# A change to a kernel

A Trainium2 kernel in raw Bass. Each change is traced through the code before it is run; then its result is given, and at the end why.

## The inputs

From the reference program:

~~~python
D_MODEL = 1024
BATCH = 1
SEQ = 512
DEPTH = 2
N_MEM = 256
N_EVEN = (DEPTH + 1) // 2
N_ODD = DEPTH // 2
ALPHA = (2.0 * DEPTH) ** 0.25
BETA = (8.0 * DEPTH) ** -0.25
LN_EPS = 1e-5
NEG = -1e30
POOL_WIDTH = D_MODEL // 2
POOL_WINDOWS = (2, 4, 8, 16)
POOL_GROUP = POOL_WIDTH // len(POOL_WINDOWS)
NSA_HEADS = 8
NSA_KV_HEADS = 2
NSA_HEAD_DIM = (D_MODEL // 2) // NSA_HEADS
NSA_GROUP = NSA_HEADS // NSA_KV_HEADS
CMP_BLOCK = 32
CMP_STRIDE = 16
SEL_BLOCK = 64
SEL_COUNT = 16
WINDOW = 512
Q_BLOCK = 128
N_BRANCH = 3
FORCE_SCORE = 1e4
ROPE_THETA = 500000.0
ROT_DIM = NSA_HEAD_DIM // 4
Q_WIDTH = NSA_HEADS * NSA_HEAD_DIM
KV_WIDTH = NSA_KV_HEADS * NSA_HEAD_DIM
GATE_WIDTH = NSA_HEADS * N_BRANCH
EVEN_SPLITS = (POOL_WIDTH, Q_WIDTH, GATE_WIDTH) + (KV_WIDTH,) * (2 * N_BRANCH)
EVEN_IN_WIDTH = sum(EVEN_SPLITS)
RNN_WIDTH = 1280
RNN_BLOCKS = 10
RNN_BLOCK_W = RNN_WIDTH // RNN_BLOCKS
CONV_WIDTH = 4
LRU_C = 8.0
X_HEADS = 4
X_HEAD_DIM = D_MODEL // X_HEADS
~~~

The reference program's inputs, by name, type and shape:

~~~text
x: float32 [1, 512, 1024]
mem: float32 [1, 256, 1024]
positions: int32 [1, 512]
e_w_in: float32 [1, 1024, 1816]
e_pool_w: float32 [1, 4, 128, 128]
e_pool_scale: float32 [1, 512]
e_cmp_pos_k: float32 [1, 32, 64]
e_cmp_pos_v: float32 [1, 32, 64]
e_cmp_wk: float32 [1, 2048, 64]
e_cmp_wv: float32 [1, 2048, 64]
e_w_out: float32 [1, 1024, 1024]
o_w_in: float32 [1, 1024, 2560]
o_conv_w: float32 [1, 4, 1280]
o_conv_b: float32 [1, 1280]
o_wa: float32 [1, 10, 128, 128]
o_ba: float32 [1, 1280]
o_wx: float32 [1, 10, 128, 128]
o_bx: float32 [1, 1280]
o_lambda: float32 [1, 1280]
o_w_out: float32 [1, 1280, 1024]
x_wq: float32 [2, 1024, 1024]
x_wkv: float32 [2, 1024, 2048]
x_wo: float32 [2, 1024, 1024]
f_w_up: float32 [2, 1024, 5632]
f_w_down: float32 [2, 2816, 1024]
ln_g: float32 [2, 3, 1024]
ln_b: float32 [2, 3, 1024]
~~~

## The kernel

This version passes the check below. Parts that the changes do not touch are left out, as marked.

~~~python
from contextlib import ExitStack
import numpy as np
import concourse.bass as bass
from concourse import mybir
F32 = mybir.dt.float32
F32R = mybir.dt.float32r
BF16 = mybir.dt.bfloat16
I32 = mybir.dt.int32
ALU = mybir.AluOpType
ACT = mybir.ActivationFunctionType
AX = mybir.AxisListType
P = 128
D = 1024
KT = D // P
SEQ = 512
TT = SEQ // P
MEM = 256
MT = MEM // P
# ... lines 19 to 23 left out
HEADS, KV_HEADS, HD = 8, 2, 64
GROUP = HEADS // KV_HEADS
GATES = HEADS * 3
CMP_BLOCK, CMP_STRIDE = 32, 16
NCMP = (SEQ - CMP_BLOCK) // CMP_STRIDE + 1
# ... lines 29 to 38 left out
BANK = 512
# ... lines 40 to 65 left out
        c[:, C_PINV + g * PAD:C_PINV + (g + 1) * PAD] = 1.0 / np.minimum(np.arange(PAD) + 1, w)
    c[:, C_INVF:C_INVF + HALF] = np.float32(500000.0) ** (-np.arange(HALF, dtype=np.float32) * np.float32(2.0) / np.float32(ROT))
    for t in range(TT):
        ends = np.arange(32) * CMP_STRIDE + CMP_BLOCK - 1
        tok = t * P + np.arange(P)
        c[:, C_CMASK + t * 32:C_CMASK + (t + 1) * 32] = np.where(ends[None, :] <= tok[:, None], 0.0, NEG)
        c[:, C_ROWOK + t] = tok >= CMP_BLOCK - 1
    return c
# ... lines 74 to 80 stand in the diff
        groups = [(f"ln{l}{i}_0", 0, 4, 4), (f"ln{l}{i}_1", 0, 4, 4)]
        return groups + [f for f in fillers if f]
    for l in range(DEPTH):
        if l:
            g += [("oin0", KT, 4, 0), ("oin1", KT, 4, 0), ("ra0", 0, 4, 0), ("ia0", 0, 4, 0)]
            g += [("oin2", KT, 4, 0), ("ra1", 0, 4, 0), ("ia1", 0, 4, 0)]
            g += [("oin3", KT, 4, 0), ("ra2", 0, 4, 0), ("oin4", KT, 4, 0)]
            g += [("oout0", RT, 0, 4), ("oout1", RT, 0, 4)]
            g += norm(1, 0)
        else:
            g += norm(0, 0, (("v0_0", KT, 2, 0), ("v0_1", KT, 2, 0)))
        g += [(f"q{l}_0", KT, 4, 4), (f"q{l}_1", KT, 4, 4)]
        g += [(f"xo{l}_0", 0, 4, 4), (f"xo{l}_1", 0, 4, 4)]
        g += [(f"wo{l}_0", KT, 0, 4), (f"wo{l}_1", KT, 0, 4)]
        g += norm(l, 1) if l else norm(0, 1, (("k1_0", KT, 4, 0), ("k1_1", KT, 4, 0)))
        g += [(f"up{l}_{n}", KT, 2, 2) for n in range(FT // 2)]
        g += [(f"dn{l}_0", FT, 0, 4), (f"dn{l}_1", FT, 0, 4)]
        if l == 0:
            g += norm(0, 2, (("v1_0", KT, 2, 0), ("v1_1", KT, 2, 0)))
    return g
PLAN = plan_groups()
INDEX = {name: i for i, (name, _, _, _) in enumerate(PLAN)}
CHUNK0 = {name: sum(k for _, k, _, _ in PLAN[:i]) for name, i in INDEX.items()}
ACT_BEFORE = {name: sum(a for _, _, a, _ in PLAN[:i]) for name, i in INDEX.items()}
DVE_BEFORE = {name: sum(v for _, _, _, v in PLAN[:i]) for name, i in INDEX.items()}
ACT_AFTER = {name: ACT_BEFORE[name] + PLAN[i][2] for name, i in INDEX.items()}
DVE_AFTER = {name: DVE_BEFORE[name] + PLAN[i][3] for name, i in INDEX.items()}
RG_SETS = [(6, 4, "oin0", 0), (2, 4, "oin1", 0), (0, 2, "oin2", 2)]
GATE_SETS = [(8, 2, "oin2"), (4, 4, "oin3"), (0, 4, "oin4")]
Y_ORDER = [first + j for first, tiles, _ in GATE_SETS for j in range(tiles)]
HELD = 8
# ... lines 112 to 116 left out
BRANCHES = ("sel", "win", "cmp")
UNIT_HEADS = [8, 4, 2, 2]
UNITS = [u for qb in range(TT) for u in
         [(qb, "cmp", 0, HEADS)] + [(qb, b, hh, UNIT_HEADS[qb]) for b in ("sel", "win")
                                    for hh in range(0, HEADS, UNIT_HEADS[qb])]]
GATE_OF = {"cmp": 0, "sel": 1, "win": 2}
def unit_width(u):
    return 32 if UNITS[u][1] == "cmp" else (UNITS[u][0] + 1) * P
def unit_blocks(u):
    qb, b, _, heads = UNITS[u]
    return [(kb, r) for kb in range(1 if b == "cmp" else qb + 1) for r in range(heads)]
assert all(4 < len(unit_blocks(u)) <= 8 for u in range(len(UNITS)))
def hybrid_trunk(nc, a, out):
    ctx = ExitStack()
    with ctx:
# ... lines 132 to 139 left out
        x_res, _ = place("x_res", [P, TT, D], F32)
        fm_hi, o_fm = place("fm_hi", [P, KT, SEQ], F32R)
        fm_lo, _ = place("fm_lo", [P, KT, SEQ], F32R)
        w_raw, _ = place("w_raw", [P, RING, COLS], F32)
        w_hi, _ = place("w_hi", [P, RING, COLS], F32R)
        w_lo, _ = place("w_lo", [P, RING, COLS], F32R)
        k_mem, o_k = place("k_mem", [P, KT, MEM], F32)
        v_mem, o_v = place("v_mem", [P, MT, D], F32)
        consts, _ = place("consts", [P, C_END], F32)
        chan, _ = place("chan", [P, V_END], F32)
        ident_b, _ = place("ident_b", [P, P], BF16)
        causal_b, _ = place("causal_b", [P, P], BF16)
        cmask_b, _ = place("cmask_b", [P, TT, 32], BF16)
        stats, _ = place("stats", [P, TT, 2, 6], F32)
        mv, _ = place("mv", [P, TT, 2], F32)
        lnc, _ = place("lnc", [P, 4, TT], F32)
        negmax, _ = place("negmax", [P, 2, HEADS], F32)
        rowsum, _ = place("rowsum", [P, 2, HEADS], F32)
        weight, _ = place("weight", [P, 2, HEADS], F32)
        gates, _ = place("gates", [P, TT, GATES], F32)
        kcT, _ = place("kcT", [P, KV_HEADS, NCMP], F32)
        vc_tok, _ = place("vc_tok", [NCMP, KV_HEADS * HD], F32)
        trig, _ = place("trig", [P, 2, TT + 1, HALF], F32)
        lru_c, _ = place("lru_c", [P, 3, RT], F32)
        cur[0] += 64
        ln_g, o_ln = place("ln_g", [P, D], F32)
        ln_b, _ = place("ln_b", [P, D], F32)
# ... lines 167 to 169 left out
        mem_hi, _ = place("mem_hi", [P, KT, MEM], F32R)
        mem_lo, _ = place("mem_lo", [P, KT, MEM], F32R)
        G = cur[0]
# ... lines 173 to 176 left out
        o_tok = at("o_tok", [P, TT, 512], F32, G)
        o_tmp = at("o_tmp", [P, HEADS * HD], F32, G + 8192)
        kc_tok = at("kc_tok", [NCMP, KV_HEADS, HD], F32, G + 12288)
        kc_dup = at("kc_dup", [NCMP, KV_HEADS, 2, HD], F32, G + 12800)
        kc_tmp = at("kc_tmp", [NCMP, 3, KV_HEADS * HALF], F32, G + 13824)
# ... lines 182 to 184 left out
        kT_hi = at("kT_hi", [P, 2, KV_HEADS, SEQ], F32R, G + 40960)
        kT_lo = at("kT_lo", [P, 2, KV_HEADS, SEQ], F32R, G + 49152)
# ... lines 187 to 189 left out
        kdup = at("kdup", [P, 2, TT, KV_HEADS, 2, HD], F32, G + 57344)
# ... lines 191 to 204 left out
        q_hi = at("q_hi", [P, KT, SEQ], F32R, G)
        q_lo = at("q_lo", [P, KT, SEQ], F32R, G + 16384)
        pxT_hi = at("pxT_hi", [P, X_HEADS // 2, 2 * MT, SEQ], F32R, G + 32768)
        pxT_lo = at("pxT_lo", [P, X_HEADS // 2, 2 * MT, SEQ], F32R, G + 49152)
        px = at("px", [P, TT, 2, MEM], F32, G + 65536)
        k_hi = at("k_hi", [P, KT, MEM], F32R, G + 73728)
        k_lo = at("k_lo", [P, KT, MEM], F32R, o_k)
# ... lines 212 to 232 left out
        held = {name: at(f"held_{name}", [P, HELD, 2, COLS], F32R, m0 if name == "oout1" else G + 32768)
                for name in BEFORE_NORM if name[:2] != "dn"}
        ps = ctx.enter_context(nc.psum_tensor("ps", [P, 8, BANK], F32))
        def sem(name):
            return ctx.enter_context(nc.semaphore(name))
        w_landed = [sem(f"w_landed{i}") for i in range(RING)]
        s_x = [sem(f"s_x{t}") for t in range(TT)]
        s_ident, tokens_turned = sem("s_ident"), sem("tokens_turned")
        s_consts, s_mem, s_rows, s_pos = sem("s_consts"), sem("s_mem"), sem("s_rows"), sem("s_pos")
        s_cmpw, s_poolw, s_lnp = sem("s_cmpw"), sem("s_poolw"), sem("s_lnp")
        s_wgates, s_posb, s_out = sem("s_wgates"), sem("s_posb"), sem("s_out")
        w_rounded, w_split, w_used = sem("w_rounded"), sem("w_split"), sem("w_used")
        tile_filled = sem("tile_filled")
        filled, evac_a, evac_d = sem("filled"), sem("evac_a"), sem("evac_d")
        a_chain, d_chain = sem("a_chain"), sem("d_chain")
# ... lines 248 to 253 stand in the diff
        kv_hi_ready, kv_ready = sem("kv_hi_ready"), sem("kv_ready")
        x_scored, x_maxed, x_exped, x_scaled = sem("x_scored"), sem("x_maxed"), sem("x_exped"), sem("x_scaled")
        x_turned, x_rounded, x_split = sem("x_turned"), sem("x_rounded"), sem("x_split")
        q_bank_filled = sem("q_bank_filled")
        ln_var, ln_sd, x_ready = sem("ln_var"), sem("ln_sd"), sem("x_ready")
        tile_turned = sem("tile_turned")
        g_hi_ready, g_ready = sem("g_hi_ready"), sem("g_ready")
        sp_ready, sp_exp, lru_ready = sem("sp_ready"), sem("sp_exp"), sem("lru_ready")
        x_tapped = sem("x_tapped")
        conv_ready, decay_ready, m2_ready, mult_ready = sem("conv_ready"), sem("decay_ready"), sem("m2_ready"), sem("mult_ready")
        h_ready, y_full, y_hi_ready, y_ready = sem("h_ready"), sem("y_full"), sem("y_hi_ready"), sem("y_ready")
        block = ctx.enter_context(nc.Block())
        ident = consts[:, C_ID:C_ID + P]
        def chunk_sources():
            def rows(w, k, cols, n):
                return [(w[k * P:(k + 1) * P, cols:cols + n], 0, n)]
            for name, steps, _, _ in PLAN:
                for k in range(steps):
# ... lines 272 to 274 left out
                    elif name == "ein2":
                        yield rows(a["e_w_in"][0], k, E_KS, 512)
                    elif name == "ein3":
                        yield rows(a["e_w_in"][0], k, E_GATE, GATES + 256)
                    elif name[:4] == "eout":
                        yield rows(a["e_w_out"][0], k, 512 * int(name[4]), 512)
                    elif name[:4] == "oout":
                        yield rows(a["o_w_out"][0], Y_ORDER[k], 512 * int(name[4]), 512)
                    elif name[:3] == "oin":
                        yield rows(a["o_w_in"][0], k, OIN_COL[int(name[3])], 512)
                    elif kind[0] == "k":
                        yield rows(a["x_wkv"][int(kind[1])], k, 512 * n, 512)
                    elif kind[0] == "v":
                        yield rows(a["x_wkv"][int(kind[1])], k, D + 512 * n, 512)
                    elif kind[0] == "q":
                        yield rows(a["x_wq"][int(kind[1])], k, 512 * n, 512)
                    elif kind[:2] == "wo":
                        yield rows(a["x_wo"][int(kind[2])], k, 512 * n, 512)
                    elif kind[:2] == "dn":
# ... lines 294 to 305 left out
        WIDTH = [sum(n for _, _, n in pieces) for pieces in CHUNKS]
        HELD_OF = {CHUNK0[name] + PLAN[INDEX[name]][1] - HELD + i: (name, i) for name in BEFORE_NORM for i in range(HELD)}
# ... lines 308 to 314 left out
        def used_before(c):
            if c in HELD_OF:
                name, i = HELD_OF[c]
                return CHUNK0[name] + i + 1 if name[:2] == "dn" else 0
            earlier = [e for e in range(max(0, c - RING - HELD), c) if e not in HELD_OF and e % RING == c % RING]
            return earlier[-1] + 1 if earlier else 0
        UP_FIRST = 3
        UP_PAIRS = (FT // 2 - UP_FIRST) // 2
        PAIR_CHUNKS, PAIR_EVACS, PAIR_TILES = 2 * KT, 4, 4
        PAIR_LANDS = PAIR_CHUNKS // RING * 32
# ... lines 325 to 331 stand in the diff
        @block.sync
        def _(sp):
            sp.dma_start(consts[:, C_ID:C_ID + P], a["consts"][:, C_ID:C_ID + P]).then_inc(s_ident, 16)
            def weights(first, last):
                for c in range(first, last):
                    if c >= RING:
                        sp.wait_ge(w_split, c - RING + 1)
                    for src, o, n in CHUNKS[c]:
                        sp.dma_start(w_raw[:, c % RING, o:o + n], src).then_inc(w_landed[c % RING], 16)
            def up_weights(l):
                weights(CHUNK0[f"up{l}_1"], CHUNK0[f"up{l}_{UP_FIRST}"])
                w = a["f_w_up"][l]
                with sp.Fori(0, UP_PAIRS) as m:
                    for i in range(PAIR_CHUNKS):
                        c, k, col = CHUNK0[f"up{l}_{UP_FIRST}"] + i, i % KT, 256 * (UP_FIRST + i // KT)
# ... lines 347 to 357 left out
            weights(0, 1)
            tokens(2)
            weights(1, 2)
            tokens(3)
            weights(2, RING)
# ... lines 363 to 365 left out
            sp.dma_start(pos_i[0:NCMP, TT:TT + 1],
                         a["positions"][0, CMP_BLOCK - 1:SEQ].rearrange("(n o) -> n o", o=1)[::CMP_STRIDE, :],
                         allow_slow_non_contiguous=True).then_inc(s_pos, 16)
            weights(RING, KT)
            sp.dma_start(mem_tok[:, :, :], a["mem"][0].rearrange("(t p) d -> p t d", p=P)).then_inc(s_mem, 16)
            pieces = [(cmp_w[half * HD:(half + 1) * HD, n, :, :], a[name][0].rearrange("(l d) e -> d l e", d=HD), s_cmpw)
                      for half in (0, 1) for n, name in enumerate(("e_cmp_wk", "e_cmp_wv"))]
            pieces.append((pool_w[:, :, :], a["e_pool_w"][0].rearrange("g c d -> c g d"), s_poolw))
            done = KT
            for i, (dst, src, signal) in enumerate(pieces):
# ... lines 376 to 384 stand in the diff
            sp.wait_ge(x_ready, TT * 2)
            ln_params(0, 2)
            up_weights(0)
            weights(CHUNK0["dn0_0"], CHUNK0["oin1"])
            sp.wait_ge(x_ready, TT * 3)
            sp.dma_start(w_gates[:, 0, :, :], a["o_wa"][0].rearrange("h i j -> i h j")).then_inc(s_wgates, 16)
            sp.dma_start(w_gates[:, 1, :, :], a["o_wx"][0].rearrange("h i j -> i h j")).then_inc(s_wgates, 16)
            sp.dma_start(posb[:, :], a["positions"][0].partition_broadcast(P)).then_inc(s_posb, 16)
            weights(CHUNK0["oin1"], CHUNK0["oout0"])
            sp.wait_ge(filled, TURNED["ra2"])
            ln_params(1, 0)
            weights(CHUNK0["oout0"], CHUNK0["q1_1"])
            sp.wait_ge(x_ready, TT * 4)
            ln_params(1, 1)
            weights(CHUNK0["q1_1"], CHUNK0["up1_1"])
# ... lines 400 to 402 left out
            weights(CHUNK0["dn1_0"], len(CHUNKS))
# ... lines 404 to 408 left out
        def group_filled(eng, name):
            if PLAN[INDEX[name]][1]:
                eng.wait_ge(w_used, CHUNK0[name] + PLAN[INDEX[name]][1])
            else:
                eng.wait_ge(filled, TURNED[name])
# ... lines 414 to 416 left out
        def bank(name, j):
            return ps[:, 4 * (INDEX[name] % 2) + j, :]
# ... lines 419 to 422 left out
        def x_bank(l, p, t):
            return ps[:, 4 * (INDEX[f"q{l}_{p}"] % 2) + t, :]
        def x_turn_bank(l, p, t):
            return x_bank(l, p, t % 2 if p else t)
        def xo_bank(l, n, j):
            return bank(f"xo{l}_{n}", (j + 2 * n) % 4)
# ... lines 429 to 436 left out
        def _(pool):
# ... lines 438 to 451 left out
            done = 0
            for l in range(DEPTH):
                first, last = CHUNK0[f"up{l}_{UP_FIRST}"], CHUNK0[f"dn{l}_1"] + FT - HELD
                last = first + (last - first) // RING * RING
                split(done, first)
                with pool.Fori(0, (last - first) // RING) as m:
                    split(first, first + RING, m)
                done = last
            split(done, len(CHUNKS))
        @block.tensor
        def _(pe):
            def begin(name, m=0):
                i = INDEX[name]
                if i >= 2:
                    evacuated(PLAN[i - 2][0], m)
                return 4 * (i % 2)
            def evacuated(name, m=0):
                if ACT_AFTER[name]:
                    pe.wait_ge(evac_a, ACT_AFTER[name] + PAIR_EVACS * m)
                if DVE_AFTER[name]:
                    pe.wait_ge(evac_d, DVE_AFTER[name] + PAIR_EVACS * m)
            def passes(outp, k, steps, w, x, w_first, clear=True):
                for n, (i, j) in enumerate(((0, 0), (0, 1), (1, 0))):
                    lhsT, rhs = (w[i], x[j]) if w_first else (x[j], w[i])
                    last = nc.tensor.matmul(outp, lhsT, rhs, start=(clear and k == 0 and n == 0),
                                            stop=(k == steps - 1 and n == 2), skip_group_check=True)
                return last
            def turn(out_, in_, n=P):
                return nc.tensor.transpose(out_, in_, ident[0:n, 0:n])
            def turn_tokens(name, tok, tiles):
                b0 = begin(name)
                for i, t in enumerate(tiles):
                    for k in range(KT):
                        last = turn(ps[:, b0 + 2 * i + k // 4, (k % 4) * P:(k % 4 + 1) * P], tok[:, t, k * P:(k + 1) * P])
                last.then_inc(filled, 1)
# ... lines 487 to 500 stand in the diff
                        ready(k)
                    kk = order[k] if order else k
                    for j in range(len(col0) if feature_major else tokens // P):
                        if feature_major:
                            w = [w_[:, col0[j]:col0[j] + P] for w_ in w_pair(c)]
                            if k < early:
                                last = passes(ps[:, b0 + j, tokens // 2:tokens], k, steps, w,
                                              [x_[:, kk, tokens // 2:tokens] for x_ in (hi, lo)], True, clear=False)
                            else:
                                last = passes(ps[:, b0 + j, :tokens], k, steps, w, (hi[:, kk, :], lo[:, kk, :]), True)
                        else:
                            last = token_tile(k, j)
                    last.then_inc(w_used, 1)
                if by_tile:
                    for j in range(TT):
                        for k in range(steps - HELD, steps):
                            if j == 0:
                                pe.wait_ge(w_split, CHUNK0[name] + k + 1)
                            last = token_tile(k, j)
                            if j == TT - 1:
                                last.then_inc(w_used, 1)
                        if j < TT - 1:
                            last.then_inc(tile_filled, 1)
                        if j == TT - 2 and by_tile != (DEPTH - 1, 2):
                            for t in (0, 1):
                                turn_normed(*by_tile, t)
            def turn_normed(l, i, t):
                pe.wait_ge(x_ready, TT * (3 * l + i) + t + 1)
                b0 = 4 * (INDEX[f"ln{l}{i}_{t // 2}"] % 2) + 2 * (t % 2)
                for k in range(KT):
                    last = turn(ps[:, b0 + k // 4, (k % 4) * P:(k % 4 + 1) * P], x_res[:, t, k * P:(k + 1) * P])
                last.then_inc(tile_turned, 1)
            def turn_late(l, i, following=None, fillers=()):
                turn_normed(l, i, 2)
                if following:
                    evacuated(f"ln{l}{i}_0")
                    early_half(following, 0, RING - 1)
                for name, feature_major in fillers[:1]:
                    product(name, mem, MEM, feature_major)
# ... lines 540 to 542 left out
                for name, feature_major in fillers[1:]:
                    product(name, mem, MEM, feature_major)
                evacuated(f"ln{l}{i}_1")
            def early_half(name, k0, k1):
                b0 = 4 * (INDEX[name] % 2)
                for k in range(k0, k1):
                    c = CHUNK0[name] + k
                    pe.wait_ge(w_split, c + 1)
                    for j in range(4):
                        w = [w_[:, j * P:(j + 1) * P] for w_ in w_pair(c)]
                        passes(ps[:, b0 + j, :SEQ // 2], k, KT, w, [x_[:, k, :SEQ // 2] for x_ in fm], True)
            pe.wait_ge(s_ident, 16)
            for t in range(TT):
                pe.wait_ge(s_x[t], 16)
                for k in range(KT):
                    last = turn(ps[:, 4 * (INDEX[f"x{t // 2}"] % 2) + 2 * (t % 2) + k // 4, (k % 4) * P:(k % 4 + 1) * P],
                                x_res[:, t, k * P:(k + 1) * P])
                last.then_inc(tokens_turned, 1)
            evacuated("x0")
            early_half("ein0", 0, RING)
            evacuated("x1")
            product("ein0", fm, SEQ, True, early=RING)
            pe.wait_ge(s_mem, 16)
            turn_tokens("tm", mem_tok, (0, 1))
            product("ein1", fm, SEQ, False)
            product("ein2", fm, SEQ, False)
            product("ein3", fm, SEQ, True, (0, GATES, GATES + P))
            b0 = 4 * (INDEX["ein3"] % 2) + 3
            pe.wait_ge(s_rows, 16 * 10)
            turn(ps[:, b0, V_POSK:V_POSK + CMP_BLOCK], rows_posk[:, :, :].rearrange("l a d -> l (a d)"), CMP_BLOCK)
# ... lines 573 to 585 stand in the diff
                for j in range(4):
                    for t in range(TT):
                        hh = 4 * n + j
                        last = turn(ps[:, b0 + j, t * P:(t + 1) * P], q_tok[:, t, hh, :, :].rearrange("p i d -> p (i d)").bitcast(F32))
                last.then_inc(filled, 1)
            b0 = begin("tk")
            pe.wait_ge(kdup_ready, 2)
            for b in (0, 1):
                for g in range(KV_HEADS):
                    for t in range(TT):
                        last = turn(ps[:, b0 + 2 * b + g, t * P:(t + 1) * P],
                                    kdup[:, b, t, g, :, :].rearrange("p a d -> p (a d)"))
            last.then_inc(filled, 1)
            b0 = begin("cmp")
            pe.wait_ge(rawpos_ready, 4)
            pe.wait_ge(s_cmpw, 64)
            for n in (0, 1):
                for l in range(CMP_BLOCK):
                    for g in range(KV_HEADS):
                        half = slice(g * HD, (g + 1) * HD)
                        src = raw_pos[half, n, l // CMP_STRIDE, l:l + (NCMP - 1) * CMP_STRIDE + 1:CMP_STRIDE]
                        nc.tensor.matmul(ps[0:NCMP, b0 + g, n * HD:(n + 1) * HD], src, cmp_w[half, n, l, :],
                                         start=(l == 0), stop=(l == CMP_BLOCK - 1))
# ... lines 609 to 621 stand in the diff
                b0 = 2 * (u % 2)
                if b == "cmp":
                    for i in (0, 1):
                        nc.tensor.matmul(ps[:, b0 + i, 0:P].rearrange("p (r n) -> p r n", n=32)[:, :, 0:NCMP], ident_b[:, :],
                                         cmask_b[:, qb, 0:NCMP].unsqueeze(1).to_broadcast([P, HEADS // 2, NCMP]),
                                         start=True, stop=False, skip_group_check=True)
                for hh in range(h0, h0 + heads):
                    c0 = (hh - h0) // 2 * unit_width(u)
                    q, g, bank_ = qT[:, hh, qb * P:(qb + 1) * P], hh // GROUP, b0 + hh % 2
                    if b == "cmp":
                        last = nc.tensor.matmul(ps[:, bank_, c0:c0 + NCMP], q.bitcast(F32), kcT[:, g, :], start=False, stop=True,
                                                skip_group_check=True)
                    else:
                        n = (qb + 1) * P
                        m = max(n, 2 * P) if c0 + 2 * P <= BANK else n
                        for i, k_ in enumerate((kT_hi, kT_lo)):
                            nc.tensor.matmul(ps[:, bank_, c0:c0 + m], q, k_[:, BRANCHES.index(b), g, :m], start=(i == 0),
                                             stop=False, skip_group_check=True)
                        last = nc.tensor.matmul(ps[:, bank_, c0 + qb * P:c0 + n], ident_b[:, :], causal_b[:, :], start=False,
                                                stop=True, skip_group_check=True)
                last.then_inc(scored, 1)
            def turn_probs(u):
                qb, b, h0, heads = UNITS[u]
                pe.wait_ge(exped, u + 1)
                blocks = unit_blocks(u)
                n = NCMP if b == "cmp" else P
                for j in (0, 4):
                    if u:
                        pe.wait_ge(copied_a if j else copied_d, u)
                    for jj, (kb, r) in enumerate(blocks[j:j + 4]):
                        p = probs_of(u, r)[:, kb * P:kb * P + n]
                        last = nc.tensor.matmul(ps[0:n, 4 + j // 4, jj * P:(jj + 1) * P], p, ident, start=True, stop=True,
                                                is_transpose=True if n == P else None)
                    last.then_inc(turned, 1)
            def weigh(u):
                qb, b, h0, heads = UNITS[u]
                pe.wait_ge(copied_d, u + 1)
                pe.wait_ge(copied_a, u + 1)
                if u >= 2:
                    pe.wait_ge(o_evac, u - 1)
                blocks = unit_blocks(u)
                for r in range(heads):
                    g = (h0 + r) // GROUP
                    mine = [(i, kb) for i, (kb, rr) in enumerate(blocks) if rr == r]
                    for i, kb in mine:
                        if b == "cmp":
                            p, v = probsT[0:NCMP, u % 2, i, :], vc_tok[:, g * HD:(g + 1) * HD]
                        else:
                            c0 = 256 * BRANCHES.index(b) + P + g * HD
                            p, v = probsT[:, u % 2, i, :], kv_tok[:, kb, c0:c0 + HD]
# ... lines 672 to 691 stand in the diff
                    def recurrence_gates(n):
                        first, tiles, _, _ = RG_SETS[n]
                        pe.wait_ge(s_wgates, 32)
                        pe.wait_ge(conv_ready, sum(s[1] for s in RG_SETS[:n + 1]))
                        for i, kind in enumerate(("ra", "ia")):
                            b0 = begin(f"{kind}{n}") if (n, i) != (2, 1) else b0 + tiles
                            for j in range(tiles):
                                last = nc.tensor.matmul(ps[:, b0 + j, :], w_gates[:, i, first + j, :], h[:, first + j, :],
                                                        start=True, stop=True)
                            if (n, i) != (2, 0):
                                last.then_inc(filled, 1)
                    product("oin0", fm, SEQ, True)
                    product("oin1", fm, SEQ, True)
                    recurrence_gates(0)
                    product("oin2", fm, SEQ, True)
                    recurrence_gates(1)
                    product("oin3", fm, SEQ, True)
                    recurrence_gates(2)
                    product("oin4", fm, SEQ, True)
                    for n in (0, 1):
                        product(f"oout{n}", (y_hi, y_lo), SEQ, False, order=Y_ORDER, by_tile=(1, 0) if n else None,
                                ready=None if n else lambda k: pe.wait_ge(y_ready, k + 1))
# ... lines 714 to 717 left out
                product(f"q{l}_0", fm, SEQ, True, early=RING * l)
                name = f"q{l}_1"
                q0 = begin(name)
                def q_part(k, j):
                    w = [w_[:, j * P:(j + 1) * P] for w_ in w_pair(CHUNK0[name] + k)]
                    return passes(ps[:, q0 + j, :], k, KT, w, [x_[:, k, :] for x_ in fm], True)
                def q_chunk(k):
                    pe.wait_ge(w_split, CHUNK0[name] + k + 1)
# ... lines 726 to 728 left out
                def x_scores(p, t):
                    for r in (0, 1):
                        for k in (0, 1):
                            i = 2 * (2 * p + r) + k
                            last = passes(x_bank(l, p, t)[:, r * MEM:(r + 1) * MEM], k, 2,
                                          (k_hi[:, i, :], k_lo[:, i, :]), [q_[:, i, t * P:(t + 1) * P] for q_ in (q_hi, q_lo)], False)
                    last.then_inc(x_scored, 1)
                def x_turn(p, t):
                    pe.wait_ge(x_scaled, x_unit(l, p, t))
                    for i in range(2 * MT):
                        m, r = i // 2, i % 2
                        last = turn(x_turn_bank(l, p, t)[:, i * P:(i + 1) * P], px[:, t, r, m * P:(m + 1) * P])
# ... lines 741 to 750 left out
                evacuated(f"q{l}_0")
# ... lines 752 to 757 left out
                for j in range(4):
                    for k in range(KT - RING, KT):
                        if j == 0:
                            pe.wait_ge(w_split, CHUNK0[name] + k + 1)
# ... lines 762 to 775 left out
                x_weigh(0, 1, 1).then_inc(filled, 1)
# ... lines 777 to 786 left out
                last.then_inc(filled, 1)
# ... lines 788 to 795 left out
                with pe.Fori(0, UP_PAIRS) as m:
                    for n in (UP_FIRST, UP_FIRST + 1):
                        product(f"up{l}_{n}", fm, SEQ, True, m=m)
                product(f"dn{l}_0", (g_hi, g_lo), SEQ, False, ready=lambda k: pe.wait_ge(g_ready, l * FT + k + 1))
                product(f"dn{l}_1", (g_hi, g_lo), SEQ, False, by_tile=(l, 2))
# ... lines 801 to 803 left out
        def _(act):
# ... lines 805 to 810 left out
            def round_chunk(c, m=0):
# ... lines 812 to 815 left out
                nc.scalar.activation(w_pair(c)[0][:, :n], w_raw[:, s, :n], ACT.Copy).then_inc(w_rounded, 1)
            def round_weights(last):
                for c in range(rounded[0], min(last, len(CHUNKS))):
                    round_chunk(c)
                rounded[0] = max(rounded[0], last)
            def round_on(n, name, step=None):
                limit = CHUNK0[name] + (PLAN[INDEX[name]][1] if step is None else step) + RING - 1
                round_weights(min(rounded[0] + n, limit))
            def filled_by(name):
                round_weights(CHUNK0[name] + PLAN[INDEX[name]][1] + RING - 1)
                group_filled(act, name)
            def turn_evac(name, hi):
                filled_by(name)
                for j in range(4):
                    copy_turned(name, hi, j)
            def copy_turned(name, hi, j):
                nc.scalar.activation(fm_target(hi, name, j), quarter(bank(name, j)), ACT.Copy).then_inc(evac_a, 1)
            def keys_evac(l, n):
                filled_by(f"k{l}_{n}")
                for j in range(4):
                    nc.scalar.activation(k_mem[:, 4 * n + j, :], bank(f"k{l}_{n}", j)[:, :MEM], ACT.Copy).then_inc(evac_a, 1)
            for t in range(TT):
# ... lines 838 to 840 left out
                round_weights(t + 1)
            round_weights(RING)
            act.wait_ge(pads_ready, 1)
            filled_by("ein0")
            for j in range(4):
                nc.scalar.activation(pool_in[:, j, PAD:], bank("ein0", j), ACT.Copy).then_inc(evac_a, 1)
# ... lines 847 to 850 left out
            filled_by("ein1")
            for j in range(4):
                nc.scalar.activation(q_tok[:, j, :, 1, :].bitcast(F32), bank("ein1", j).rearrange("p (h d) -> p h d", d=HD), ACT.Copy, scale=HD ** -0.5).then_inc(evac_a, 1)
            filled_by("ein2")
            for j in range(4):
                nc.scalar.activation(kv_tok[:, j, :], bank("ein2", j), ACT.Copy).then_inc(evac_a, 1)
            for t in range(TT):
                act.wait_ge(q_rotated, t + 1)
                nc.scalar.activation(q_tok[:, t, :, 0, :], q_tok[:, t, :, 1, :].bitcast(F32), ACT.Copy).then_inc(q_hi_ready, 1)
            filled_by("ein3")
            nc.scalar.activation(gateT[:, :], bank("ein3", 0)[0:GATES, :], ACT.Sigmoid).then_inc(evac_a, 1)
            for n in (0, 1):
# ... lines 863 to 873 stand in the diff
                    nc.scalar.activation(qT[:, 4 * n + j, :], bank(f"tq{n}", j), ACT.Copy).then_inc(evac_a, 1)
            filled_by("tk")
            for j in range(4):
                nc.scalar.activation(kT_hi[:, j // 2, j % 2, :], bank("tk", j), ACT.Copy).then_inc(evac_a, 1)
            filled_by("cmp")
            b0 = 4 * (INDEX["cmp"] % 2)
            cmp_banks = ps[0:NCMP, b0:b0 + 2, :]
# ... lines 881 to 890 stand in the diff
                for r in range(heads):
                    hh = h0 + r
                    n, c0 = NCMP if b == "cmp" else (qb + 1) * P, r // 2 * unit_width(u)
                    last = nc.scalar.activation(probs_of(u, r)[:, :n], ps[:, 2 * (u % 2) + hh % 2, c0:c0 + n], ACT.Exp,
                                                bias=negmax[:, u % 2, r:r + 1], accum_out=rowsum[:, u % 2, r:r + 1])
                last.then_inc(exped, 1)
            def turned_copy(u):
                n, m = NCMP if UNITS[u][1] == "cmp" else P, len(unit_blocks(u)) - 4
                act.wait_ge(turned, 2 * u + 2)
                nc.scalar.activation(probsT[0:n, u % 2, 4:4 + m, :].rearrange("p b q -> p (b q)"), ps[0:n, 5, 0:m * P],
                                     ACT.Copy).then_inc(copied_a, 1)
            exps(0)
            exps(1)
            for u in range(len(UNITS)):
                turned_copy(u)
                if u + 2 < len(UNITS):
                    act.wait_ge(summed, u + 1)
                    exps(u + 2)
            filled_by("to")
            for t in range(TT):
                nc.scalar.activation(fm_hi[:, 4:8, t * P:(t + 1) * P], quarter(bank("to", t)), ACT.Copy).then_inc(evac_a, 1)
            def values_evac(l, n):
                filled_by(f"v{l}_{n}")
                for m in range(MT):
                    nc.scalar.activation(v_mem[:, m, 512 * n:512 * (n + 1)], bank(f"v{l}_{n}", m), ACT.Copy).then_inc(evac_a, 1)
            def norm(l, i, fillers=None):
                v, turns = 3 * l + i, (l, i) != (DEPTH - 1, 2)
                last = (("eout1", "oout1")[l], f"wo{l}_1", f"dn{l}_1")[i]
                following = CHUNK0[last] + PLAN[INDEX[last]][1]
                round_weights(following)
# ... lines 921 to 929 left out
                round_weights(following + 1)
                deviation(1)
                round_weights(following + RING - 1)
# ... lines 933 to 936 left out
                round_weights(following + RING)
# ... lines 938 to 940 left out
                if fillers:
                    round_weights(following + KT + RING - 1)
# ... lines 943 to 946 left out
            for l in range(DEPTH):
                if l:
                    def gelus(n):
                        first, tiles, name = GATE_SETS[n]
                        filled_by(name)
                        for j in range(tiles):
                            nc.scalar.activation(gelu[:, first + j, :], bank(name, j), ACT.Gelu_apprx_tanh).then_inc(evac_a, 1)
                    def y_rounded(n, meanwhile):
                        first, tiles, _ = GATE_SETS[n]
                        for j in range(tiles):
                            i = sum(s[1] for s in GATE_SETS[:n]) + j
                            act.wait_ge(y_full, i + 1)
                            nc.scalar.activation(y_hi[:, first + j, :], h[:, first + j, :], ACT.Copy).then_inc(y_hi_ready, 1)
# ... lines 960 to 963 left out
                    def x_evac(n):
                        first, tiles, name, b = RG_SETS[n]
                        if n >= 2:
                            act.wait_ge(conv_ready, sum(s[1] for s in RG_SETS[:n - 1]))
                        act.wait_ge(pads_ready, 2)
                        filled_by(name)
                        for j in range(tiles):
                            nc.scalar.activation(x_pad[:, n % 2, j, CONV - 1:], bank(name, b + j), ACT.Copy).then_inc(evac_a, 1)
# ... lines 972 to 976 left out
                    def decays(n, meanwhile):
# ... lines 978 to 992 left out
                        for j in range(tiles):
                            if n:
                                act.wait_ge(h_ready, sum(s[1] for s in RG_SETS[:n - 1]) + j + 1)
# ... lines 996 to 1003 left out
                    def multipliers(n, meanwhile):
                        done = sum(s[1] for s in RG_SETS[:n])
                        for j in range(RG_SETS[n][1]):
                            round_on(1 + (j == 0), meanwhile)
                            act.wait_ge(m2_ready, done + j + 1)
# ... lines 1009 to 1028 left out
                for i in range(8):
# ... lines 1030 to 1034 left out
                    nc.scalar.activation(hi, full, ACT.Copy).then_inc(kv_hi_ready, 1)
                def q_evac(n, j):
                    nc.scalar.activation(q_hi[:, 4 * n + j, :], bank(f"q{l}_{n}", j), ACT.Copy, scale=X_HD ** -0.5).then_inc(evac_a, 1)
# ... lines 1038 to 1046 left out
                def x_copy(p, t):
                    act.wait_ge(x_turned, x_unit(l, p, t))
                    nc.scalar.activation(pxT_hi[:, p, :, t * P:(t + 1) * P], quarter(x_turn_bank(l, p, t)), ACT.Copy).then_inc(x_rounded, 1)
# ... lines 1050 to 1074 left out
                for n in (0, 1):
                    filled_by(f"xo{l}_{n}")
                    for j in range(4):
                        nc.scalar.activation(fm_hi[:, 4 * n + j, :], xo_bank(l, n, j), ACT.Copy).then_inc(evac_a, 1)
                norm(l, 1, None if l else (lambda: keys_evac(1, 0), lambda: keys_evac(1, 1)))
                def up_evac(n, m=0):
                    name = f"up{l}_{n}"
                    act.wait_ge(w_used, CHUNK0[name] + KT + PAIR_CHUNKS * m)
                    for j in (0, 1):
                        if n:
                            act.wait_ge(evac_d, DVE_BEFORE[name] - 1 + j + PAIR_EVACS * m)
                        nc.scalar.activation(silu[:, j, :], bank(name, j), ACT.Silu).then_inc(evac_a, 1)
                    for j in (0, 1):
                        act.wait_ge(evac_d, DVE_BEFORE[name] + j + 1 + PAIR_EVACS * m)
                        nc.scalar.activation(tile_of(g_hi, 2 * n + j, m), gf[:, j, :], ACT.Copy).then_inc(g_hi_ready, 1)
# ... lines 1090 to 1103 left out
        def _(dve):
# ... lines 1105 to 1109 left out
            def low_part(lo, full, hi, done):
                nc.vector.tensor_tensor(lo, full, hi.bitcast(F32), ALU.subtract).then_inc(done, 1)
# ... lines 1112 to 1161 left out
            def rotate(x1, x2, cos, sin, tmp, done=None):
# ... lines 1163 to 1171 left out
                else:
                    last.then_inc(done, 1)
            dve.wait_ge(trig_ready, 2)
            dve.wait_ge(evac_a, ACT_AFTER["ein1"])
# ... lines 1176 to 1180 left out
            dve.wait_ge(evac_a, ACT_AFTER["ein2"])
# ... lines 1182 to 1197 left out
            dve.wait_ge(evac_a, ACT_AFTER["ein3"])
# ... lines 1199 to 1205 left out
            for j in range(4):
                dve.wait_ge(evac_a, ACT_BEFORE["mix"] + j + 1)
                nc.vector.scalar_tensor_tensor(out=fm_lo[:, j, :], in0=bank("mix", j), scalar=chan[:, V_PSCALE + j:V_PSCALE + j + 1],
                                               in1=fm_hi[:, j, :].bitcast(F32), op0=ALU.mult, op1=ALU.subtract).then_inc(evac_d, 1)
            for n in (0, 1):
                group_filled(dve, f"tq{n}")
                for j in (2, 3):
                    nc.vector.tensor_copy(qT[:, 4 * n + j, :], bank(f"tq{n}", j)).then_inc(evac_d, 1)
            for j in range(4):
                dve.wait_ge(evac_a, ACT_BEFORE["tk"] + j + 1)
                low_part(kT_lo[:, j // 2, j % 2, :], bank("tk", j), kT_hi[:, j // 2, j % 2, :], evac_d)
            dve.wait_ge(evac_a, ACT_BEFORE["cmp"] + 1)
# ... lines 1218 to 1223 left out
            def row_max(u):
                qb, b, h0, heads = UNITS[u]
# ... lines 1226 to 1230 left out
            dve.wait_ge(evac_a, ACT_AFTER["cmp"])
# ... lines 1232 to 1234 left out
            for u, (qb, b, h0, heads) in enumerate(UNITS):
                n = NCMP if b == "cmp" else P
                dve.wait_ge(turned, 2 * u + 1)
                nc.vector.tensor_copy(probsT[0:n, u % 2, 0:4, :].rearrange("p b q -> p (b q)"), ps[0:n, 4, :]).then_inc(copied_d, 1)
# ... lines 1239 to 1251 left out
                if b == "cmp":
                    nc.vector.tensor_tensor(dst.rearrange("p (r d) -> p r d", d=HD), o, wb, ALU.mult).then_inc(o_evac, 1)
                    dve.wait_ge(o_evac, u + 1)
                else:
                    nc.vector.tensor_tensor(o_tmp[:, 0:heads * HD].rearrange("p (r d) -> p r d", d=HD), o, wb, ALU.mult).then_inc(o_evac, 1)
                    dve.wait_ge(o_evac, u + 1)
                    added += 1
                    nc.vector.tensor_tensor(dst, dst, o_tmp[:, 0:heads * HD], ALU.add).then_inc(o_ready, 1)
                    dve.wait_ge(o_ready, added)
            for t in range(TT):
                dve.wait_ge(evac_a, ACT_BEFORE["to"] + t + 1)
# ... lines 1263 to 1315 left out
            for l in range(DEPTH):
                if l == 0:
                    norm(0, 0, ("eout0", "eout1"))
                if l:
# ... lines 1320 to 1345 left out
                    def conv(n):
                        first, tiles, name, b = RG_SETS[n]
                        for j in range(tiles):
                            cw = lambda k: chan[:, V_CONVW + k * RT + first + j:V_CONVW + k * RT + first + j + 1]
                            if n in TAPPED:
                                dve.wait_ge(x_tapped, sum(RG_SETS[m][1] for m in TAPPED if m < n) + j + 1)
# ... lines 1352 to 1361 left out
                    def multipliers_squared(n):
                        first, tiles, _, _ = RG_SETS[n]
                        done = sum(s[1] for s in RG_SETS[:n])
                        dve.wait_ge(evac_a, ACT_AFTER[f"ia{n}" if n < 2 else "ra2"])
                        for j in range(tiles):
                            a_, i_ = RA[n][:, j, :], IB[n][:, j, :]
                            dve.wait_ge(decay_ready, done + j + 1)
# ... lines 1369 to 1372 left out
                    def recurrence(n):
                        first, tiles, _, _ = RG_SETS[n]
                        done = sum(s[1] for s in RG_SETS[:n])
                        for j in range(tiles):
                            a_, i_ = RA[n][:, j, :], IB[n][:, j, :]
                            dve.wait_ge(mult_ready, done + j + 1)
# ... lines 1379 to 1382 left out
                        dve.wait_ge(h_ready, done + tiles)
# ... lines 1384 to 1476 left out
                def up_product(n, m=0):
                    name = f"up{l}_{n}"
                    dve.wait_ge(w_used, CHUNK0[name] + KT + PAIR_CHUNKS * m)
                    for j in (0, 1):
# ... lines 1481 to 1485 left out
                        nc.vector.tensor_tensor(gf[:, j, :], silu[:, j, :], bank(name, 2 + j), ALU.mult).then_inc(evac_d, 1)
# ... lines 1487 to 1511 left out
~~~

## The check

Each version is built for the chip and then run in the instruction-level simulator with its race detector on. The run must end, and the outputs must be finite and agree with the reference within bounds. A version can fail by a data race, a semaphore race, a deadlock, NaN or inf, wrong values, a read of memory that it has not written, or a refusal by the build. The simulator fills memory that was never written with NaN and refuses most reads of bytes that still belong to an earlier tile. The race detector takes semaphore waits and drains, with what follows from them, as order. Queue order serves between TensorE's matmuls and transposes, except in the row-tile case below; on another engine it does not order a compute instruction's write after an earlier compute instruction's read, whatever the distance. It also counts as data races, when nothing orders them, two engines on one PSUM bank and 32-partition quadrant, reads included; two matmuls from different row tiles of one tiling mode into one bank and quadrant; and two Pool instructions in which different Q7 cores both read or both write the same 16 partitions, the cores being counted from each operand's start partition. A wait on an engine's compute instruction covers its earlier compute instructions. Most reads of SBUF or PSUM bytes last written under another tensor's name are refused, padding included.

## Change 1, to the kernel above

~~~diff
--- before.py
+++ after.py
@@ -74,7 +74,7 @@
 def plan_groups():
     g = [("x0", 0, 4, 4), ("x1", 0, 4, 4)]
     g += [("ein0", KT, 4, 0), ("tm", 0, 4, 4), ("ein1", KT, 4, 0), ("ein2", KT, 4, 0), ("ein3", KT, 4, 0)]
-    g += [("k0_0", KT, 4, 0), ("mix", 0, 4, 4), ("tq0", 0, 2, 2), ("tq1", 0, 2, 2), ("tk", 0, 4, 4), ("cmp", 0, 3, 0), ("k0_1", KT, 4, 0), ("tkc", 0, 2, 0)]
+    g += [("mix", 0, 4, 4), ("k0_0", KT, 4, 0), ("tq0", 0, 2, 2), ("tq1", 0, 2, 2), ("tk", 0, 4, 4), ("cmp", 0, 3, 0), ("k0_1", KT, 4, 0), ("tkc", 0, 0, 0)]
     g += [("attn", 0, 0, 0), ("to", 0, 4, 4)]
     g += [("eout0", KT, 0, 4), ("eout1", KT, 0, 4)]
     def norm(l, i, fillers=(None, None)):
@@ -248,6 +248,7 @@
         tables_ready, ang_ready, trig_ready, pads_ready = sem("tables_ready"), sem("ang_ready"), sem("trig_ready"), sem("pads_ready")
         pooled_ready, q_rotated, q_hi_ready, q_ready = sem("pooled_ready"), sem("q_rotated"), sem("q_hi_ready"), sem("q_ready")
         kdup_ready, rawpos_ready, kcdup_ready = sem("kdup_ready"), sem("rawpos_ready"), sem("kcdup_ready")
+        kc_ready = sem("kc_ready")
         scored, maxed, exped, turned = sem("scored"), sem("maxed"), sem("exped"), sem("turned")
         copied_d, copied_a, summed = sem("copied_d"), sem("copied_a"), sem("summed")
         pv_done, o_evac, o_ready = sem("pv_done"), sem("o_evac"), sem("o_ready")
@@ -325,7 +326,7 @@
         assert PAIR_CHUNKS % RING == 0 and UP_FIRST + 2 * UP_PAIRS == FT // 2
         TURNED = {}
         for name, steps, na, nd in PLAN:
-            if name == "k0_0":
+            if name == "mix":
                 TURNED["chan"] = len(TURNED) + 1
             if steps == 0 and "attn" not in name and name[:2] != "ln" and name not in ("x0", "x1"):
                 TURNED[name] = len(TURNED) + 1
@@ -376,9 +377,9 @@
                 weights(done, CHUNK0["ein1"] + 2 * i)
                 done = CHUNK0["ein1"] + 2 * i
                 sp.dma_start(dst, src).then_inc(signal, 16)
-            weights(done, CHUNK0["ein3"])
+            weights(done, CHUNK0["eout0"] + 2)
             ln_params(0, 0)
-            weights(CHUNK0["ein3"], CHUNK0["q0_1"])
+            weights(CHUNK0["eout0"] + 2, CHUNK0["q0_1"])
             sp.wait_ge(x_ready, TT * 1)
             ln_params(0, 1)
             weights(CHUNK0["q0_1"], CHUNK0["up0_1"])
@@ -487,14 +488,14 @@
             fm = (fm_hi, fm_lo)
             mem = (mem_hi, mem_lo)
             def product(name, act, tokens, feature_major, col0=(0, P, 2 * P, 3 * P), ready=None, order=None, early=0, m=0,
-                        by_tile=None):
-                b0, steps = 4 * (INDEX[name] % 2) if early else begin(name, m), PLAN[INDEX[name]][1]
+                        by_tile=None, chunks=None):
+                b0, steps = 4 * (INDEX[name] % 2) if early or (chunks and chunks[0]) else begin(name, m), PLAN[INDEX[name]][1]
                 hi, lo = act
                 def token_tile(k, j):
                     c, kk = CHUNK0[name] + k, order[k] if order else k
                     return passes(ps[:, b0 + j, :WIDTH[c]], k, steps, [w_[:, :WIDTH[c]] for w_ in w_pair(c)],
                                   [x_[:, kk, j * P:(j + 1) * P] for x_ in (hi, lo)], False)
-                for k in range(steps - HELD if by_tile else steps):
+                for k in range(*(chunks or (0, steps - HELD if by_tile else steps))):
                     c = CHUNK0[name] + k
                     pe.wait_ge(w_split, c + 1 + PAIR_CHUNKS * m)
                     if ready:
@@ -573,13 +574,13 @@
             turn(ps[:, b0, V_POSV:V_POSV + CMP_BLOCK], rows_posv[:, :, :].rearrange("l a d -> l (a d)"), CMP_BLOCK)
             turn(ps[:, b0, V_PSCALE:V_PSCALE + 4], rows_ps[:, :], 4)
             turn(ps[:, b0, V_CONVW:V_END], rows_rg[:, :], V_END - V_CONVW).then_inc(filled, 1)
-            product("k0_0", mem, MEM, True)
             b0 = begin("mix")
             pe.wait_ge(s_poolw, 16)
             pe.wait_ge(pooled_ready, 4)
             for g in range(4):
                 last = nc.tensor.matmul(ps[:, b0 + g, :], pool_w[:, g, :], pool_in[:, g, PAD:], start=True, stop=True)
             last.then_inc(filled, 1)
+            product("k0_0", mem, MEM, True)
             pe.wait_ge(q_ready, 1)
             for n in (0, 1):
                 b0 = begin(f"tq{n}")
@@ -609,13 +610,14 @@
             for t in range(TT):
                 last = turn(ps[:, b0 + 2, t * GATES:(t + 1) * GATES], gateT[:, t * P:(t + 1) * P], GATES)
             last.then_inc(filled, 1)
-            product("k0_1", mem, MEM, True)
+            product("k0_1", mem, MEM, True, chunks=(0, KT - 1))
             b0 = begin("tkc")
             pe.wait_ge(kcdup_ready, 1)
             for g in range(KV_HEADS):
                 last = turn(ps[:, b0 + g, 0:NCMP], kc_dup[:, g, :, :].rearrange("p a d -> p (a d)"), NCMP)
             last.then_inc(filled, 1)
-            evacuated("tkc")
+            product("k0_1", mem, MEM, True, chunks=(KT - 1, KT))
+            pe.wait_ge(kc_ready, KV_HEADS)
             pe.wait_ge(tables_ready, 3)
             def scores(u):
                 qb, b, h0, heads = UNITS[u]
@@ -672,20 +674,30 @@
                         last = nc.tensor.matmul(ps[:, 6 + u % 2, r * HD:(r + 1) * HD], p, v, start=(i == mine[0][0]),
                                                 stop=(i == mine[-1][0]))
                 last.then_inc(pv_done, 1)
+            def turn_output(t):
+                pe.wait_ge(o_ready, sum(b != "cmp" and qb <= t for qb, b, _, _ in UNITS))
+                for k in range(4):
+                    last = turn(ps[:, 4 * (INDEX["to"] % 2) + t, k * P:(k + 1) * P], o_tok[:, t, k * P:(k + 1) * P])
+                return last
             scores(0)
             scores(1)
+            evacuated("k0_1")
             for u in range(len(UNITS)):
                 turn_probs(u)
                 if u + 2 < len(UNITS):
                     scores(u + 2)
+                for t in {len(UNITS) - 2: (0, 1), len(UNITS) - 1: (2,)}.get(u, ()):
+                    turn_output(t)
                 weigh(u)
-            pe.wait_ge(o_ready, len(UNITS) - TT)
-            b0 = 4 * (INDEX["to"] % 2)
-            for t in range(TT):
-                for k in range(4):
-                    last = turn(ps[:, b0 + t, k * P:(k + 1) * P], o_tok[:, t, k * P:(k + 1) * P])
-            last.then_inc(filled, 1)
-            product("eout0", fm, SEQ, False, ready=lambda k: evacuated(("mix", "to")[k // 4]) if k % 4 == 0 else None)
+            def eout0_ready(k):
+                if k == 0:
+                    pe.wait_ge(o_evac, len(UNITS))
+                    evacuated("mix")
+                elif k == 1:
+                    turn_output(TT - 1).then_inc(filled, 1)
+                elif k == 4:
+                    evacuated("to")
+            product("eout0", fm, SEQ, False, ready=eout0_ready)
             product("eout1", fm, SEQ, False, by_tile=(0, 0))
             for l in range(DEPTH):
                 if l:
@@ -863,11 +875,11 @@
                 nc.scalar.activation(raw_cmp[:, n, :], bank("ein3", 1 + n), ACT.Copy).then_inc(evac_a, 1)
             act.wait_ge(filled, TURNED["chan"])
             nc.scalar.activation(chan[:, :], bank("ein3", 3)[:, 0:V_END], ACT.Copy).then_inc(evac_a, 1)
-            keys_evac(0, 0)
             filled_by("mix")
             for j in range(4):
                 nc.scalar.activation(fm_hi[:, j, :], bank("mix", j), ACT.Copy,
                                      scale=chan[:, V_PSCALE + j:V_PSCALE + j + 1]).then_inc(evac_a, 1)
+            keys_evac(0, 0)
             for n in (0, 1):
                 filled_by(f"tq{n}")
                 for j in (0, 1):
@@ -881,10 +893,11 @@
             nc.scalar.activation(kc_tok[:, :, :], cmp_banks[:, :, 0:HD], ACT.Copy).then_inc(evac_a, 1)
             nc.scalar.activation(vc_tok[:, :].rearrange("n (g d) -> n g d", d=HD), cmp_banks[:, :, HD:2 * HD], ACT.Copy).then_inc(evac_a, 1)
             nc.scalar.activation(gates[:, :, :].rearrange("p t c -> p (t c)"), bank("cmp", 2)[:, 0:TT * GATES], ACT.Copy).then_inc(evac_a, 1)
+            round_weights(CHUNK0["k0_1"] + KT)
+            group_filled(act, "tkc")
+            for g in range(KV_HEADS):
+                nc.scalar.activation(kcT[:, g, :], bank("tkc", g)[:, 0:NCMP], ACT.Copy).then_inc(kc_ready, 1)
             keys_evac(0, 1)
-            filled_by("tkc")
-            for g in range(KV_HEADS):
-                nc.scalar.activation(kcT[:, g, :], bank("tkc", g)[:, 0:NCMP], ACT.Copy).then_inc(evac_a, 1)
             def exps(u):
                 qb, b, h0, heads = UNITS[u]
                 act.wait_ge(maxed, u + 1)
~~~

### Trace

1. The hunks in order.
 - `PLAN`: `mix` goes before `k0_0`; `tkc` evacuations go 2 to 0.
 - New semaphore `kc_ready`.
 - `TURNED["chan"]` is counted at `mix`.
 - SP: `ln_params(0, 0)` moves behind weights up to `eout0`+2.
 - `product` gains `chunks`.
 - PE: `k0_0` follows `mix`; `k0_1` is split 7+1 around `tkc`; `kc_ready` replaces `evacuated("tkc")`.
 - PE: `turn_output(t)` writes the `to` banks during attention and inside `eout0`; `evacuated("k0_1")` follows the first scores.
 - ACT: `keys_evac(0, 0)` goes behind `mix`; `kcT` copies go before `keys_evac(0, 1)`.

2. Indices: x0 0, x1 1, ein0 2, tm 3, ein1 4, ein2 5, ein3 6, mix 7, k0_0 8, tq0 9, tq1 10, tk 11, cmp 12, k0_1 13, tkc 14, attn 15, to 16, eout0 17. Odd ones have banks 4-7, even ones 0-3. `begin` waits for the group two earlier: mix for ein2, k0_0 for ein3, tq0 for mix, tq1 for k0_0. No bank is overwritten before its evacuation. `TURNED`: tm 1, chan 2, mix 3, the order in which PE increments `filled`.

3. Does ACT's evac order still match the counts? ACT does gateT, two raw_cmp and chan (4 for ein3), then four mix, then four k0_0, as `PLAN` sums them. DVE's `ACT_BEFORE["mix"] + j + 1` therefore names the right copies. `fm_hi` is overwritten only after `filled` shows mix, behind all ein3 matmuls in PE order. Counts agree.

4. Who orders the write of `chan` before its read as a scale on ACT? The write is `activation(chan[:, :], bank("ein3", 3)...)`, the fourth ein3 evac. The next ACT work is now `filled_by("mix")`, then `activation(fm_hi[:, j, :], ..., scale=chan[...])`. `filled_by` calls `round_weights(CHUNK0["mix"] + 0 + RING - 1)` = 32 + RING - 1. `filled_by("ein3")` had already rounded to 24 + 8 + RING - 1, the same number, so no rounding falls between. The only wait left is `filled` >= 3.

5. What does `filled` = 3 imply? PE makes the chan transposes (`filled` 2), then `begin("mix")`, `s_poolw`, `pooled_ready` 4, and the matmuls. `begin("mix")` waits `ACT_AFTER["ein2"]`, four evacuations short of chan. In the old plan mix had index 8, and its `begin` waited `ACT_AFTER["ein3"]`, which includes the chan copy; the later `filled` then proved to ACT that its own chan write had landed. That wait is gone from in front of mix: it now sits in `begin("k0_0")`, issued after mix has signalled.

6. Can another path carry it? The `w_split` waits of ein3 concern chunks up to 31, rounded before chan. `s_poolw` is a DMA. The increments of `pooled_ready` are in lines left out; the printed pooling input is ein0's `pool_in`, and no printed line ties it to chan. DVE's `evac_a` wait on `ACT_AFTER["ein3"]` precedes its raw-position work, and ACT does not wait for that work here.

7. Does ACT's queue order suffice? The Trainium skill's VectorE page states that a same-engine read after write is not safe without a semaphore, and that a ScalarE accumulator output used as the next operation's `scale` was read stale. The kernel itself guards such steps, as in DVE's `dve.wait_ge(o_evac, u + 1)` behind its own write. Here the scale columns `V_PSCALE` are read by the very next ACT instruction, with no wait on evac_a. Two accesses to `chan` stand unordered.

8. Do the `k0_1` pieces interlock? `chunks=(0, 7)` has a falsy first element, so `begin` waits tk; `(7, 8)` takes b0 = 4 directly. `start` is true only at k = 0 and `stop` at k = 7, so accumulation is continuous. tkc writes banks 0-1 in between, after cmp's evacuation. ACT rounds chunk 47 before waiting for tkc; PE needs only chunks 40-46 to reach tkc. Chunk 47 needs nothing from `kc_ready`. No cycle.

9. `kcT` has two copies and `kc_ready` reaches 2, which PE awaits before `scores(0)` and `scores(1)` reuse banks 0-3. Banks 4-7 hold k0_1 until `evacuated("k0_1")`, ahead of `turn_probs(0)`, whose writes go to banks 4-5. `ACT_AFTER["tkc"]` with zero added equals k0_1's count. Closed.

10. Is `turn_output` early for its banks? UNITS number 3+5+9+9 = 26. At u = 24, `turn_probs(24)` has waited `exped` 25, so score banks 0-1 are free; t = 0, 1 write banks 0, 1 and wait o_ready 2 and 6. Unit 25 still has banks 2-3. At u = 25, `exped` 26 frees them and t = 2 writes bank 2 with o_ready 14, met by units already weighed. t = 3 writes bank 3 after o_ready 22, with all weighing issued. No overlap.

11. `eout0` takes banks 4-7. At k = 0 it waits `o_evac` 26 (banks 6-7 read), and `weigh(25)` already waited both copies from banks 4-5. Tiles 0-3 of fm are awaited through `evacuated("mix")`. The `filled` for `to` comes at k = 1, needing chunks 48 and 49 split; ACT rounds 48 + RING - 1 chunks before waiting, enough for RING of at least 3, and the value of RING is left out. SP brings both before `ln_params(0, 0)`.

12. SP's longer first run waits only on `w_split`, c = 49 needing 50 - RING, which GpSimd reaches without layer-norm parameters. The body of `ln_params` is left out, but it comes later than before, which its `s_lnp` consumer would meet with a wait.

13. The attention and `tkc` restructuring closes on the printed waits. The `chan` scale read on ACT does not: its old order came through `begin("mix")` on ein3, and every schedule now has write and read adjacent with no covering wait. The one reservation is the unseen producer of `pooled_ready`. The forecast is a data race on `chan`.

Verdict before the run: it fails with a data race (chance of passing: 21 in 100).

### Result

The version failed with a data race.

~~~text
RaceCondition: Single-core race (core 0)
READ(chan_58) without proper synchronization with prior op WRITE(chan_58) which is Activation instruction #69, but this READ is only synchronized with Activation instructions through #62.
Prior Instruction I-9371 : ACT Activation wait:S[filled]>=2 out=[dt.float32@chan_58_set:[[148, 128], [1, 148]]] in=[dt.float32@ps_set+1536:[[4096, 128], [1, 148]], 0, 1, 0] func=ActivationFunctionType.Copy  update:S[evac_a]++1
Current Instruction I-9373 : ACT Activation wait:S[filled]>=3 out=[dt.float32r@fm_hi_50_set:[[4096, 128], [1, 512]]] in=[dt.float32@ps_set+2048:[[4096, 128], [1, 512]], 0, dt.float32@chan_58_set+64:[[148, 128], [1, 1]], 0] func=ActivationFunctionType.Copy  update:S[evac_a]++1
~~~

## Trying a fix

Steps 5 and 7 found it: I-9371 writes `chan_58` as Activation #69, and I-9373 reads its scale behind `filled` >= 3 alone, synchronized only through #62. The repair must supply ACT's own wait on `evac_a` for all ein3 evacuations, keeping mix early.

~~~diff
--- before.py
+++ after.py
@@ -877,4 +877,5 @@
             nc.scalar.activation(chan[:, :], bank("ein3", 3)[:, 0:V_END], ACT.Copy).then_inc(evac_a, 1)
             filled_by("mix")
+            act.wait_ge(evac_a, ACT_AFTER["ein3"])
             for j in range(4):
                 nc.scalar.activation(fm_hi[:, j, :], bank("mix", j), ACT.Copy,
~~~

The count is 28, and the `chan` copy makes the 28th increment, so the wait orders all four scale reads behind it. It asks only for earlier ACT work and cannot close a cycle. The plan, banks and counts stay as they are. What remains is a second fault hidden by the first, perhaps in the moved layer-norm load or early output transposes, where left-out lines matter. Chance of passing: 85 in 100.

The patched version passed the check.

The pass confirms that the added wait orders the `scale` reads, and that no second fault stood behind the race in the simulator; the patched version was not run on a chip. It cures the fault and keeps the whole change. It gives up only ACT's overlap of its own `chan` copy with the first `mix` copy. "The repair must supply ACT's own wait" is too strong: PE's `evacuated("ein3")` before the `mix` matmuls would also serve.

## Why change 1 failed

Queue order on ACT does not make a later read of its own output safe: the race detector's rule, and the Trainium skill's VectorE page agrees for a ScalarE accumulator output. Before the change, PE's `begin("mix")` proved the copy complete ahead of the signal. Here an ordinary output feeds the scale, and PE's time on `mix` may hide the gap, so the chip is exposed but harm is not settled (not run).

The trace in hindsight. The forecast was right. Steps 4, 5 and 7 decided it and hold. The recount holds too: indices 7 for `mix` and 17 for `eout0`, `filled` 2 and 3, chunks 40 to 47 for `k0_1`, 26 units, and `o_ready` 2, 6, 14 and 22. Step 6 rested on the left-out producer of `pooled_ready`; the message settles that doubt, since no path reached the write. Step 11 left RING open, and step 12 relied on the left-out body of `ln_params` and its consumer; the patched version, which keeps both changes, passed the simulator check.

To carry over. When groups that share alternating PSUM banks are reordered, list for each group whose bank wait now names another group which evacuations that wait used to cover, and check whether any read of an evacuated buffer, on the same engine too, such as a ScalarE `scale` operand, was ordered only by that wait.
